# A change to a kernel

A Trainium2 kernel in Tile. Each change is traced through the code before it is run; then its result is given, and at the end why.

## The inputs

From the reference program:

~~~python
D_MODEL = 1024
BATCH = 1
SEQ = 512
DEPTH = 1
D_MIX = 2 * D_MODEL
D_ML = D_MIX // 2
N_ML_HEADS = 4
ML_HEAD_DIM = D_ML // N_ML_HEADS
QK_CONV = 4
ML_CHUNK = 128
D_CV = D_MIX - D_ML
CV_KERNEL = 31
N_IN = 2 * D_ML + D_ML + D_ML + 2 * N_ML_HEADS + 2 * D_CV
D_FF = ((8 * D_MODEL // 3 + 127) // 128) * 128
FFN_KERNEL = 3
N_MOD = 6
EPS = 1e-6
kernel_name = "hymba_style_mlstm_conformer_convffn_block"
_drawn_inputs = setup_inputs
def setup_inputs(seed: int = 0) -> dict:
    key = jax.random.key(seed)
    ks = jax.random.split(key, 24)
    def nrm(k, shape, scale):
        return jax.random.normal(k, shape, jnp.float32) * scale
    def gain(k, shape):
        return 1.0 + nrm(k, shape, 0.05)
    Ly = DEPTH
    fbias = jnp.linspace(3.0, 6.0, N_ML_HEADS, dtype=jnp.float32)[None, :] + nrm(ks[9], (Ly, N_ML_HEADS), 0.1)
    return {
        "x": nrm(ks[0], (BATCH, SEQ, D_MODEL), 1.0),
        "c": nrm(ks[1], (BATCH, D_MODEL), 1.0),
        "ada_w": nrm(ks[2], (Ly, D_MODEL, N_MOD * D_MODEL), 0.5 * D_MODEL ** -0.5),
        "ada_b": nrm(ks[3], (Ly, N_MOD * D_MODEL), 0.02),
        "mix_pre_g": gain(ks[4], (Ly, D_MODEL)),
        "mix_post_g": gain(ks[5], (Ly, D_MODEL)),
        "w_in": nrm(ks[6], (Ly, D_MODEL, N_IN), D_MODEL ** -0.5),
        "qk_conv_w": nrm(ks[7], (Ly, QK_CONV, 2 * D_ML), QK_CONV ** -0.5),
        "qk_conv_b": nrm(ks[8], (Ly, 2 * D_ML), 0.02),
        "igate_b": nrm(ks[10], (Ly, N_ML_HEADS), 0.1),
        "fgate_b": fbias,
        "ml_norm_g": gain(ks[11], (Ly, D_ML)),
        "cv_dw_w": nrm(ks[12], (Ly, CV_KERNEL, D_CV), CV_KERNEL ** -0.5),
        "cv_dw_b": nrm(ks[13], (Ly, D_CV), 0.02),
        "cv_ln_g": gain(ks[14], (Ly, D_CV)),
        "cv_ln_b": nrm(ks[15], (Ly, D_CV), 0.02),
        "w_out": nrm(ks[16], (Ly, D_MIX, D_MODEL), D_MIX ** -0.5),
        "ffn_pre_g": gain(ks[17], (Ly, D_MODEL)),
        "ffn_post_g": gain(ks[18], (Ly, D_MODEL)),
        "ffn_up": nrm(ks[19], (Ly, D_MODEL, 2 * D_FF), D_MODEL ** -0.5),
        "ffn_conv_w": nrm(ks[20], (Ly, FFN_KERNEL, 2 * D_FF), FFN_KERNEL ** -0.5),
        "ffn_conv_b": nrm(ks[21], (Ly, 2 * D_FF), 0.02),
        "ffn_down": nrm(ks[22], (Ly, D_FF, D_MODEL), D_FF ** -0.5),
    }
def setup_inputs(seed=0):
    import zlib
    import numpy as np
    out = dict(_drawn_inputs(seed))
    spreads = {}
    factors = {'mix_pre_g': 3.764,
     'mix_post_g': 3.507,
     'qk_conv_b': 64.0,
     'igate_b': 200.0,
     'ml_norm_g': 5.96,
     'cv_dw_b': 6.54,
     'cv_ln_g': 4.35,
     'cv_ln_b': 22.314,
     'ffn_pre_g': 3.004,
     'ffn_post_g': 3.99,
     'ffn_conv_b': 7.391}
    for name, (base, spread) in spreads.items():
        noise = np.random.default_rng([zlib.crc32(name.encode()), seed]).standard_normal(out[name].shape)
        drawn = base * np.exp(spread * noise) if base else spread * noise
        out[name] = __import__('jax').numpy.asarray(drawn.astype(out[name].dtype))
    for name, factor in factors.items():
        out[name] = (out[name] * factor).astype(out[name].dtype)
    return out
~~~

## The kernel

This version passes the check below. Parts that the changes do not touch are left out, as marked.

~~~python
from contextlib import ExitStack, contextmanager
import numpy as np
import concourse.bass as bass
import concourse.tile as tile
from concourse import mybir
from concourse._compat import with_exitstack
from concourse.masks import make_identity
F32 = mybir.dt.float32
F32R = mybir.dt.float32r
BF16 = mybir.dt.bfloat16
AF = mybir.ActivationFunctionType
ALU = mybir.AluOpType
PSUM = bass.MemoryType.PSUM
P = 128
D = 1024
T = 512
KT = D // P
NT = T // P
H = 4
DH = 256
DFF = 2816
NF = DFF // P
CK = 31
LATER = 100000
EPS = 1e-6
SLOTS = 44
ADAS = 2
SIDE = 5
WARM = (3, 8, 8, 2, 10)
CVS = 4
WSLOTS = 20
RAWS = 2
VEC = {}
# ... lines 34 to 41 left out
NVEC = _n
MIX = [*range(6), *range(8, 14), 6, 7, 14, 15]
@with_exitstack
def decoder_layer(ctx, tc, w_glu0, x, c, adaT, vecs, w_glu, w_qko, w_v0, w_v, w_out, w_up, w_down, out):
    nc = tc.nc
    V, S, G, PE = nc.vector, nc.scalar, nc.gpsimd, nc.tensor
    const = ctx.enter_context(tc.tile_pool(name="const", bufs=1))
    slots = ctx.enter_context(tc.tile_pool(name="slots", bufs=SLOTS))
    wpool = ctx.enter_context(tc.tile_pool(name="wpool", bufs=WSLOTS))
    raws = ctx.enter_context(tc.tile_pool(name="raws", bufs=RAWS))
    upool = ctx.enter_context(tc.tile_pool(name="upool", bufs=1))
    dram = ctx.enter_context(tc.tile_pool(name="dram", bufs=1, space=bass.MemoryType.DRAM))
    adas = ctx.enter_context(tc.tile_pool(name="adas", bufs=ADAS))
    small = ctx.enter_context(tc.tile_pool(name="small", bufs=6))
    psum = ctx.enter_context(tc.tile_pool(name="psum", bufs=1, space=PSUM))
    early_pool = tc.tile_pool(name="early", bufs=2)
    early_raws = early_pool.__enter__()
    @contextmanager
    def in_order():
        traced = nc.cur_bb.bb.instructions
        first = traced[-1]
        yield
        a = next(i for i in reversed(range(len(traced))) if traced[i] is first) + 1
        last = {}
        for ins in traced[a:]:
            if ins.engine in (V.engine, S.engine, G.engine):
                if ins.engine in last:
                    tc.add_manual_dep(ins, last[ins.engine].name, mybir.DependencyInfo(mybir.DependencyClass.NoSync, mybir.DependencyReason.DATA),
                                      reason="program order")
                last[ins.engine] = ins
    def slot(name, dt=F32):
        return slots.tile([P, T], dt, tag="t", name=name)
    def mmbank(name):
        return psum.tile([P, T], F32, tag="mm", bufs=4, name=name)
    def atbank(name):
        return psum.tile([P, T], F32, tag="at", bufs=2, name=name)
    cspool = tc.tile_pool(name="cspool", bufs=1, space=PSUM)
    cps = cspool.__enter__().tile([P, D], F32, name="cps")
    cvpool = []
    def cvbank(name):
        return cvpool[0].tile([P, T], F32, tag="cv", name=name)
    ident = const.tile([P, P], F32, name="ident")
    make_identity(nc, ident)
    ones = const.tile([P, P], F32, name="ones")
    V.memset(ones, 1.0)
    tri = const.tile([P, P], F32, name="tri")
    G.affine_select(out=tri, in_=ones, pattern=[[1, P]], compare_op=ALU.is_ge, fill=0.0, base=0, channel_multiplier=-1)
    cmask = const.tile([P, P], F32, name="cmask")
    V.memset(cmask, 0.0)
    G.affine_select(out=cmask, in_=cmask, pattern=[[1, P]], compare_op=ALU.is_ge, fill=1e30, base=0, channel_multiplier=-1)
    zero = const.tile([P, 1], F32, name="zero")
    V.memset(zero, 0.0)
    mhalf = const.tile([P, NT], F32, name="mhalf")
    V.memset(mhalf, -0.5)
    vec = const.tile([P, NVEC], F32, name="vec")
    cb = const.tile([P, D], F32, name="cb")
    crow = slots.tile([P, T], F32, tag="t", name="crow"), slots.tile([P, T], F32, tag="t", name="crow")
    for hf in range(2):
        nc.sync.dma_start(crow[hf][:1, :], c[hf * T : (hf + 1) * T].rearrange("(a n) -> a n", a=1))
    xn = [[slot(f"xn{tt}_{hf}") for hf in range(2)] for tt in range(NT)]
    def x_load(tts):
        for tt in tts:
            for hf in range(2):
                (nc.scalar if hf else nc.sync).dma_start(xn[tt][hf], x[tt * P : (tt + 1) * P, hf * T : (hf + 1) * T])
    x_load(range(2))
    FIRST = VEC["mix_pre_g"][1]
    def vcol(name, i):
        a = VEC[name][0] + i
        return vec[:, a : a + 1]
    def vcols(name, i, n):
        a = VEC[name][0] + i
        return vec[:, a : a + n]
    first_silu = const.tile([P, 1], F32, name="first_silu")
    S.activation(first_silu, zero, AF.Silu)
    for hf in range(2):
# ... lines 117 to 119 left out
    mod = const.tile([P, 48], F32, name="mod")
    spare = []
    cvw = const.tile([P, CK * KT], F32, name="cvw")
    ghalf = const.tile([P, KT], F32, name="ghalf")
    def ada_block(i, behind):
        if i % 6 < 4 and 24 <= i < 40:
            r = spare[0][:, 2 * (i % 6) : 2 * (i % 6) + 2, :].rearrange("p j t -> p (j t)")
        else:
            r = adas.tile([P, D], F32, tag="ada", name=f"ada_{i}")
        nc.scalar.dma_start(r, adaT[i // 2][:, (i % 2) * D : (i % 2 + 1) * D])
        junk = small.tile([P, D], BF16, tag="junk", bufs=1, name=f"junk_{i}")
        t = V.scalar_tensor_tensor(out=junk, in0=r, scalar=1.0, in1=cb, op0=ALU.mult, op1=ALU.mult, accum_out=mod[:, i : i + 1])
        tc.add_manual_dep(t.ins, behind.ins.name, mybir.DependencyInfo(mybir.DependencyClass.NoSync, mybir.DependencyReason.DATA),
                          reason="order on VectorE")
    def ada_done(a, b):
        V.tensor_tensor(out=mod[:, a:b], in0=mod[:, a:b], in1=vcols("ada_b", a, b - a), op=ALU.add)
    def w_split(src, name, pool=None, tag="w", eng=None):
        n = src.shape[1]
        pool = pool or wpool
        hi = pool.tile([P, T], F32R, tag=tag, name=f"{name}h")
        lo = pool.tile([P, T], F32R, tag=tag, name=f"{name}l")
        S.activation(hi[:, :n], src, AF.Copy)
        (eng or G).tensor_tensor(out=lo[:, :n], in0=src, in1=hi[:, :n].bitcast(F32), op=ALU.subtract)
        return hi, lo
    def w_load(view, name, pool=None, tag="w"):
        n = view.shape[1]
        r = raws.tile([P, 2048], F32, tag="raw", name=name)
        nc.sync.dma_start(r[:, :n], view)
        return [w_split(r[:, a : min(a + T, n)], f"{name}_{a}", pool, tag) for a in range(0, n, T)]
    def blk(pieces, b):
        hi, lo = pieces[b // 4]
        a = (b % 4) * P
        return hi[:, a : a + P], lo[:, a : a + P]
    def mm3(ps, a, b, start, stop, again=False):
        for i, (l, r) in enumerate(((a[0], b[0]), (a[0], b[1]), (a[1], b[0]))):
            PE.matmul(ps, l, r, start=start and i == 0, stop=stop and i == 2, skip_group_check=again)
    def colsum(acc, n, name):
        ps = atbank(name)
        for i in range(n // P):
            PE.matmul(ps[:, i : i + 1], acc[:, i * P : (i + 1) * P], ones[:, :1], start=True, stop=True)
        return ps
    def bcast(col, n, name, bank=atbank):
        ps = bank(name)
        for i in range(n // P):
            PE.matmul(ps[:, i * P : (i + 1) * P], col[:, i : i + 1].to_broadcast([P, P]), ident, start=True, stop=True)
        return ps
    def rms_bcast(ps, n, scale, name, bank=atbank):
        m = n // P
        t = small.tile([P, NT], F32, tag="rt", name=f"{name}_t")
        V.tensor_scalar(out=t[:, :m], in0=ps[:, :m], scalar1=scale, scalar2=EPS, op0=ALU.mult, op1=ALU.add)
        r = small.tile([P, NT], F32, tag="rr", name=f"{name}_r")
        G.tensor_tensor(out=r[:, :m], in0=t[:, :m], in1=mhalf[:, :m], op=ALU.pow)
        return bcast(r, n, f"{name}_b", bank)
    def rms_factor(acc, n, scale, name):
        return rms_bcast(colsum(acc, n, f"{name}_s"), n, scale, name)
    RD = float(D) ** 0.5
    first = []
    def first_load(k):
        r = (raws if k % 4 < 2 else early_raws).tile([P, 2048], F32, tag="raw", name=f"ada{k}")
        for i in range(2):
            nc.sync.dma_start(r[:, i * D : (i + 1) * D], adaT[k][:, i * D : (i + 1) * D])
        first.append(r)
    first_load(0)
    nc.sync.dma_start(vec[:, :FIRST], vecs[:, :FIRST])
    def turn_x(j, tt):
        PE.transpose(xT_ps[j][:, tt * P : (tt + 1) * P], xn[tt][j // NT][:, j % NT * P : (j % NT + 1) * P], ident)
    xT_ps = [mmbank(f"xT{j}") if j % 6 < 4 else atbank(f"xT{j}") for j in range(KT)]
    def x_scale(tt, xs):
        for hf in range(2):
            if hf or tt == NT - 1:
                S.activation(xn[tt][hf], xn[tt][hf], AF.Identity, scale=xs[:, 1:])
            else:
                V.tensor_scalar(out=xn[tt][hf], in0=xn[tt][hf], scalar1=xs[:, 1:], scalar2=None, op0=ALU.mult)
            for i in range(NT if hf == 0 else 2):
                turn_x(NT * hf + i, tt)
    def keep_busy(n, j=5):
        for _ in range(n):
            PE.transpose(xT_ps[j][:, 3 * P :], ident, ident)
# ... lines 198 to 202 left out
    for tt in range(NT):
        xsq = small.tile([P, 2], F32, tag="adap", name=f"xsq{tt}")
        V.scalar_tensor_tensor(out=xjunks[1], in0=xn[tt][1], scalar=1.0, in1=xn[tt][1], op0=ALU.mult, op1=ALU.mult, accum_out=xsq[:, 1:])
        S.activation(xjunks[0], xn[tt][0], AF.Square, accum_out=xsq[:, :1])
        xs = small.tile([P, 2], F32, tag="gsk", name=f"xs{tt}")
# ... lines 208 to 217 left out
    bp1 = const.tile([P, KT], F32, name="bp1")
    G.tensor_scalar(out=bp1, in0=vcols("ada_b", 0, 2 * KT).rearrange("p (j two) -> p j two", two=2)[:, :, 0], scalar1=1.0, scalar2=None,
                    op0=ALU.add)
    g32 = const.tile([P, KT], F32, name="g32")
    G.tensor_scalar(out=g32, in0=vcols("mix_pre_g", 0, KT), scalar1=RD, scalar2=None, op0=ALU.mult)
    xr = [slot(f"xr{j}") for j in range(KT)]
    for j in range(6, KT):
        for tt in range(NT):
# ... lines 226 to 228 left out
    def x_out(j, eng):
        if eng is S:
            S.activation(xr[j], xT_ps[j], AF.Copy)
        else:
            V.tensor_copy(xr[j], xT_ps[j])
    def u_tiles(name):
        hi = upool.tile([P, KT, T], F32R, tag="uh", name=f"{name}h")
        lo = upool.tile([P, KT, T], F32R, tag="ul", name=f"{name}l")
        return hi, lo, [(hi[:, j, :], lo[:, j, :]) for j in range(KT)]
    _, _, u = u_tiles("u")
    def make_u(j, src, n, gs, sh, rb, hi, lo, name):
        t = slots.tile([P, T], F32, tag="t", name=f"{name}t")[:, :n]
        V.scalar_tensor_tensor(out=t, in0=src, scalar=gs, in1=rb, op0=ALU.mult, op1=ALU.mult)
        S.activation(hi, t, AF.Identity, bias=sh)
        V.scalar_tensor_tensor(out=lo, in0=t, scalar=sh, in1=hi.bitcast(F32), op0=ALU.add, op1=ALU.subtract)
# ... lines 244 to 246 left out
    def glu_weights(i):
        glu_w[i] = w_load(w_glu[i], f"wglu{i}")
    banks0 = [mmbank(f"glu{i}") if i < 4 else atbank(f"glu{i}") for i in range(G0)]
    def part_sum(k, i):
        if i == 0:
            parts[k] = small.tile([P, 2], F32, tag="adap", name=f"adap{k}"), small.tile([P, 2], F32, tag="gsk", name=f"gsk{k}")
        part = parts[k][0]
        junk = small.tile([P, D], BF16, tag="junk", bufs=1, name=f"junk{k}_{i}")
        V.scalar_tensor_tensor(out=junk, in0=first[k][:, i * D : (i + 1) * D], scalar=1.0, in1=cps, op0=ALU.mult, op1=ALU.mult,
                               accum_out=part[:, i : i + 1])
    def part_gains(k):
        part, gsk = parts[k]
        V.tensor_scalar(out=gsk[:, :1], in0=part[:, :1], scalar1=bp1[:, k : k + 1], scalar2=g32[:, k : k + 1], op0=ALU.add, op1=ALU.mult)
        V.tensor_scalar(out=gsk[:, 1:], in0=part[:, 1:], scalar1=vcol("ada_b", 2 * k + 1), scalar2=None, op0=ALU.add)
    parts = {}
    rows0 = {}
    def w_rows(k):
        rows0[k] = adas.tile([P, D], F32, tag="ada", name=f"wglu0_{k}")
        nc.sync.dma_start(rows0[k][:, : G0 * P], w_glu0[k])
    def w_part(k, a, n):
        wk.append(w_split(rows0[k][:, a : a + n], f"wglu0_{k}_{a}"))
    def glu_pass(ps, i, p):
        a, b = ((0, 0), (1, 0), (0, 1))[p]
        PE.matmul(ps, blk(wk, i)[a], u[k][b], start=k == 0 and p == 0, stop=k == KT - 1 and p == 1)
    for k in range(KT):
# ... lines 272 to 281 left out
        hi, lo = u[k]
        if k == 0:
# ... lines 284 to 292 left out
            w_part(k, T, (G0 - 4) * P)
            V.tensor_scalar(out=xr[0], in0=xT_ps[0], scalar1=sc, scalar2=sh, op0=ALU.mult, op1=ALU.add)
            for j, eng in ((6, S), (4, V), (7, S), (5, S)):
                x_out(j, eng)
            G.tensor_tensor(out=lo, in0=xr[k], in1=hi.bitcast(F32), op=ALU.subtract)
            for i, p in ((0, 0), (1, 0), (0, 1), (2, 0), (1, 1), (3, 0), (2, 1), (4, 0), (3, 1), (5, 0), (4, 1), (5, 1)):
                glu_pass(banks0[i], i, p)
            for i, ps in enumerate(banks0):
                glu_pass(ps, i, 2)
        else:
            w_part(k, 0, T)
            w_part(k, T, (G0 - 4) * P)
# ... lines 305 to 307 left out
            sc, sh = parts[k][1][:, :1], parts[k][1][:, 1:]
            S.activation(hi, xr[k], AF.Identity, scale=sc, bias=sh)
            S.activation(xr[k], xr[k], AF.Identity, scale=sc, bias=sh)
            (V if k == KT - 1 else G).tensor_tensor(out=lo, in0=xr[k], in1=hi.bitcast(F32), op=ALU.subtract)
            if k < KT - 1:
                for p in range(3):
                    for i, ps in enumerate(banks0):
                        glu_pass(ps, i, p)
            else:
                for i, ps in enumerate(banks0):
                    glu_pass(ps, i, 0)
# ... lines 319 to 331 left out
    vpool = ctx.enter_context(tc.tile_pool(name="vpool", bufs=2))
    cvs = ctx.enter_context(tc.tile_pool(name="cvs", bufs=CVS))
    cvpool.append(ctx.enter_context(tc.tile_pool(name="cvpool", bufs=2, space=PSUM)))
    cvx = [None] * KT
    def glu_gate(i):
        t = slot(f"gt{i}")
        S.activation(t, glu_ps[i, 1], AF.Tanh, scale=0.5)
        V.scalar_tensor_tensor(out=t, in0=t, scalar=1.0, in1=glu_ps[i, 0], op0=ALU.add, op1=ALU.mult)
        cvx[i] = t
    def proj(ps, pieces, off):
        for k in range(KT):
            mm3(ps, blk(pieces, off + k), u[k], k == 0, k == KT - 1)
# ... lines 344 to 353 left out
    gz = const.tile([P, NT, 2 * H], F32, name="gz")
    GB = 2 * H
    def make_v(h):
        n = DH + (0 if h else GB)
        wv = []
        for q in range(0, KT, 4):
            r = raws.tile([P, 2048], F32, tag="raw", name=f"wv{h}_{q}")
            nc.sync.dma_start(r[:, : 4 * n], w_v[h - 1, q // 4] if h else w_v0[q // 4])
            if h:
                for i in range(2):
                    hi, lo = w_split(r[:, i * 2 * n : (i + 1) * 2 * n], f"wv{h}_{q + i}")
                    wv += [(hi[:, :n], lo[:, :n]), (hi[:, n:], lo[:, n:])]
            else:
                wv += [tuple(w[:, :n] for w in w_split(r[:, i * n : (i + 1) * n], f"wv{h}_{q + i}")) for i in range(4)]
        va = vpool.tile([P, 2 * T + 8], F32, tag="vh", name=f"v{h}").rearrange("p (c n) -> p c n", c=NT)
# ... lines 369 to 371 left out
        for tt, ps in enumerate(banks):
# ... lines 373 to 380 left out
    def conv4(ps, i, name):
        t = slot(f"{name}c")
        w = lambda tap: vcol("qk_conv_w", tap * 16 + i)
        S.activation(t, ps, AF.Identity, bias=vcol("qk_conv_b", i), scale=w(3))
        for d in range(1, 4):
            last_e[0] = V.scalar_tensor_tensor(out=t[:, d:], in0=ps[:, : T - d], scalar=w(3 - d), in1=t[:, d:], op0=ALU.mult, op1=ALU.add)
        S.activation(t, t, AF.Silu)
        return t
    hy = [None] * (2 * KT)
    heads = {}
    def head_load(h):
        pieces = []
        for part in range(3):
            pieces += w_load(w_qko[3 * h + part], f"wqko{h}_{part}")
        heads[h] = (pieces, [], [], [])
# ... lines 396 to 410 left out
    def attention(h):
        _, qs, ks, so = heads[h]
# ... lines 413 to 420 left out
        ssq = small.tile([P, NT], F32, tag="ssq", name=f"ssq{h}")
        dm = small.tile([P, NT], F32, tag="dm", name=f"dm{h}")
        hn = [slot(f"hn{h}_{i}") for i in range(2)]
        for tt in range(NT):
# ... lines 425 to 428 left out
            junk = small.tile([P, DH], BF16, tag="junk2", bufs=2, name=f"junko{h}_{tt}")
# ... lines 430 to 435 left out
        rd = small.tile([P, NT], F32, tag="rd", name=f"rd{h}")
        fac = small.tile([P, NT], F32, tag="fac", name=f"fac{h}")
# ... lines 438 to 443 left out
        for tt in range(NT):
# ... lines 445 to 459 left out
    for _ in make_v(0):
        pass
    def g16(name):
        return const.tile([P, NT, H], F32, name=name)
    fpre = gz[:, :, H : 2 * H]
    fa, fe, fu, fl, fr, lf = (g16(f"g_{i}") for i in ("fa", "fe", "fu", "fl", "fr", "lf"))
# ... lines 466 to 474 left out
    OFF = [0, 512, 896, 1152]
    NS = [T - cc * P for cc in range(NT)]
    PLACE = [(0, 0), (1, 0), (2, 0), (1, 384)]
    def head_tiles(name, dt, three=None):
        three = three or [slots.tile([P, T], dt, tag="t", name=f"{name}{i}") for i in range(3)]
        return [three[s][:, a : a + n] for (s, a), n in zip(PLACE, NS)]
    E = [None] * H
    LO = 32
    Mhl = const.tile([P, T], F32R, name="Mhl")
    G.memset(Mhl.bitcast(F32), 0.0)
    pick = const.tile([P, H], F32R, name="pick")
# ... lines 486 to 488 left out
    def make_E(h):
        mb = atbank(f"Mb{h}")
        PE.matmul(mb, pick[:, h : h + 1].to_broadcast([P, P]), Mhl, start=True, stop=True)
        md = slot(f"Md{h}")
        V.tensor_tensor(out=md.rearrange("p (t m) -> p t m", t=NT), in0=mb.rearrange("p (t m) -> p t m", t=NT),
                        in1=cmask[:, None, :].to_broadcast([P, NT, P]), op=ALU.add)
        E[h] = head_tiles(f"E{h}", F32)
        for cc in range(NT):
            b = ga[:, cc, h : h + 1]
            S.activation(E[h][cc][:, :P], md[:, cc * P : (cc + 1) * P], AF.Exp, bias=b, scale=-1.0)
            if cc < NT - 1:
                S.activation(E[h][cc][:, P:], mb[:, (cc + 1) * P :], AF.Exp, bias=b, scale=-1.0)
# ... lines 501 to 505 left out
    for d in range(NT):
        PE.matmul(fv[:, d:, :], ones if d else tri, lf[:, : NT - d, :], start=d == 0, stop=d == NT - 1)
    Fc, ga = g16("Fc"), g16("ga")
    V.tensor_copy(Fc, fv)
# ... lines 510 to 513 left out
    for tt in range(NT):
        PE.transpose(aps[:H, tt * P : (tt + 1) * P], ga[:, tt, :], ident)
    Mr = slot("Mr")[:H, :]
    V.tensor_tensor_scan(out=Mr, data0=aps[:H, :], data1=zero[:H, :].to_broadcast([H, T]), initial=0.0, op0=ALU.max, op1=ALU.max)
    S.activation(Mhl[:H, :], Mr, AF.Copy)
# ... lines 519 to 522 left out
    for tt in range(NT):
# ... lines 524 to 529 left out
    RD = float(D) ** 0.5
    gains = const.tile([P, 4 * KT], F32, name="gains")
    rows_d = [dram.tile([D], F32, tag=f"row{i}", name=f"row_d{i}") for i in range(4)]
    def send_rows(a, n, queue=nc.scalar):
        ps = mmbank(f"gT{a}") if a == KT else atbank(f"gT{a}")
        PE.transpose(ps[:n, :P], gains[:, a : a + n], ident)
        t = slot(f"gTs{a}")[:, :P]
        V.tensor_copy(t[:n, :], ps[:n, :P])
        for i in range(n // KT):
            queue.dma_start(rows_d[a // KT + i].rearrange("(j p) -> j p", p=P), t[i * KT : (i + 1) * KT, :])
    def row(i, make, name, queue=nc.scalar):
        rows = make(name) if make is not cvtile else [make(f"{name}r{hf}") for hf in range(2)]
        for hf, r in enumerate(rows):
            queue.dma_start(r, rows_d[i][hf * T : (hf + 1) * T].partition_broadcast(P))
        return rows
    def gain(i, first, g):
        V.scalar_tensor_tensor(out=gains[:, i * KT : (i + 1) * KT], in0=mod[:, first : first + KT], scalar=RD, in1=vcols(g, 0, KT),
                               op0=ALU.mult, op1=ALU.mult)
    x1_d = [[dram.tile([P, T], F32, tag=f"x1d{tt}_{hf}", name=f"x1d{tt}_{hf}") for hf in range(2)] for tt in range(NT)]
    def cvtile(name):
        return cvs.tile([P, T], F32, tag="cvs", name=name)
    def sq_sum(src, col, name):
        junk = small.tile([P, T], BF16, tag="junk", bufs=1, name=f"{name}junk")
        S.activation(junk, src, AF.Square, accum_out=col)
    last_factor = [None]
    def token_factor(sq, name):
        t = small.tile([P, 1], F32, tag="tt", name=f"{name}t")
        last_factor[0] = V.tensor_scalar(out=t, in0=sq[:, :1], scalar1=sq[:, 1:2], scalar2=D * EPS, op0=ALU.add, op1=ALU.add)
        r = small.tile([P, 1], F32, tag="tr", name=f"{name}r")
        G.tensor_tensor(out=r, in0=t, in1=mhalf[:, :1], op=ALU.pow)
        return r
    def tok(tt):
        return slice(tt * P, (tt + 1) * P)
    KA = 8
    sc2 = mod[:, 24:40].rearrange("p (j two) -> p j two", two=2)
    msq = const.tile([P, 2 * NT], F32, name="msq")
    def wo_rows(hf, g):
        return w_load(w_out[hf, g], f"wo{hf}_{g}")
    mixa = [mmbank(f"mixa{tt}") for tt in range(NT)]
    def mix_first(n):
        if n % 4 == 0:
            wo[0] = wo_rows(0, n // 4)
        k = MIX[n]
        for tt, ps in enumerate(mixa):
            mm3(ps, (hy[k][0][:, tok(tt)], hy[k][1][:, tok(tt)]), wo[0][n % 4], n == 0, n == 2 * KT - 1)
    ys = [None] * KT
    ysum = const.tile([P, T], F32, name="ysum")
    ysq = const.tile([P, T], F32, name="ysq")
    def behind(ins, anchor):
        tc.add_manual_dep(ins.ins, anchor.ins.name, mybir.DependencyInfo(mybir.DependencyClass.NoSync, mybir.DependencyReason.DATA),
                          reason="order on an engine")
    def conv_tile(j, every=CK):
# ... lines 582 to 585 left out
        for d in range(1, SIDE + 1):
            t = cvs.tile([P, T], F32, tag="cvs", name=f"cs{j}_{d}")
# ... lines 588 to 614 left out
    FREE = 5
    tc.cur_priority += LATER
    for j in range(FREE):
        for _ in conv_tile(j):
            pass
    tc.cur_priority -= LATER
    def taps():
        for j in range(FREE, KT):
            yield from conv_tile(j, 5)
            yield
    paced = taps()
    def pace():
        tc.cur_priority += LATER
        next(paced, None)
        tc.cur_priority -= LATER
    def norm_mean():
        tot = cvbank("ytot")
        PE.matmul(tot, ones, ysum, start=True, stop=True)
        dm = cvtile("ydm")
        V.scalar_tensor_tensor(out=dm, in0=tot, scalar=-1.0 / P, in1=ysum, op0=ALU.mult, op1=ALU.add)
        S.activation(dm, dm, AF.Square, scale=KT**-0.5)
        V.tensor_tensor(out=ysq, in0=ysq, in1=dm, op=ALU.add)
        for j in range(KT):
            V.scalar_tensor_tensor(out=ys[j], in0=tot, scalar=-1.0 / D, in1=ys[j], op0=ALU.mult, op1=ALU.add)
    yr = []
    def norm_sums():
        yr.append(colsum(ysq, T, "ry_s"))
    def norm_rows():
        yb = rms_bcast(yr[0], T, 1.0 / D, "ry", cvbank)
        for j in range(KT):
            V.tensor_tensor(out=ys[j], in0=ys[j], in1=yb, op=ALU.mult)
            S.activation(ys[j], ys[j], AF.Silu, bias=vcol("cv_ln_b", j), scale=vcol("cv_ln_g", j))
            hi, lo = slot(f"yh{j}", F32R), slot(f"yl{j}", F32R)
            S.activation(hi, ys[j], AF.Copy)
            V.tensor_tensor(out=lo, in0=ys[j], in1=hi.bitcast(F32), op=ALU.subtract)
            hy[KT + j] = (hi, lo)
    for h in range(H - 1):
# ... lines 652 to 684 left out
        if h < H - 2:
            turns = steps
        else:
            for _ in steps:
                pass
# ... lines 690 to 718 left out
    for _ in steps:
        pass
    spare.append(upool.tile([P, KT, T], F32, tag="ul", name="spare"))
# ... lines 722 to 724 left out
    for n in range(10, 2 * KT):
        mix_first(n)
        if n == 10:
            send_rows(0, KT)
    mg = [slot(f"mg{tt}") for tt in range(NT)]
    x1 = [[slot(f"x1_{tt}_{hf}") for hf in range(2)] for tt in range(NT)]
    wide1 = vpool.tile([P, 2 * T + 8], F32, tag="vh", name="g1r")
    g1r = row(0, lambda n: [wide1[:, :T], wide1[:, T : 2 * T]], "g1")
    for tt in range(NT):
        for hf in range(2):
            nc.scalar.dma_start(x1[tt][hf], x[tok(tt), hf * T : (hf + 1) * T])
    for tt, ps in enumerate(mixa):
        V.tensor_tensor(out=mg[tt], in0=ps, in1=g1r[0], op=ALU.mult)
        sq_sum(ps, msq[:, 2 * tt : 2 * tt + 1], f"mixa{tt}")
    banks = [atbank(f"mixb{tt}") if tt < 2 else cvbank(f"mixb{tt}") for tt in range(NT)]
    for n_, k in enumerate(MIX[:KA]):
        if n_ % 4 == 0:
            wo = wo_rows(1, n_ // 4)
        for tt, ps in enumerate(banks):
# ... lines 744 to 748 left out
    HT = T // 2
    u2h = upool.tile([P, 2, KT, HT], F32R, tag="uh", name="u2h")
    u2l = upool.tile([P, 2, KT, HT], F32R, tag="ul", name="u2l")
    uns = {}
    def chain_sums(tt):
        ps = banks[tt]
        sq_sum(ps, msq[:, 2 * tt + 1 : 2 * tt + 2], f"mixb{tt}")
        un = adas.tile([P, D], F32, tag="ada", name=f"un{tt}")
        uns[tt] = [un[:, :T], un[:, T:]]
        V.tensor_tensor(out=uns[tt][1], in0=ps, in1=g1r[1], op=ALU.mult)
        return token_factor(msq[:, 2 * tt : 2 * tt + 2], f"rm{tt}")
    def chain_x(tt, r):
        xsq = small.tile([P, 2], F32, tag="xsq", name=f"xsq{tt}")
        for hf, m in enumerate((mg[tt], uns[tt][1])):
            V.scalar_tensor_tensor(out=x1[tt][hf], in0=m, scalar=r, in1=x1[tt][hf], op0=ALU.mult, op1=ALU.add)
            sq_sum(x1[tt][hf], xsq[:, hf : hf + 1], f"x1_{tt}_{hf}")
        for hf, un in enumerate(uns[tt]):
            V.tensor_tensor(out=un, in0=x1[tt][hf], in1=gs2r[hf], op=ALU.mult)
        return token_factor(xsq, f"rf{tt}")
    def chain_u(tt, r):
        for hf, un in enumerate(uns[tt]):
            V.scalar_tensor_tensor(out=un, in0=un, scalar=r, in1=sh2r[hf], op0=ALU.mult, op1=ALU.add)
    turned = {}
    def turn_tile(tt):
        turned[tt] = [atbank(f"xT{tt}_{hf}") for hf in range(2)]
        for tp, un in zip(turned[tt], uns[tt]):
            for i in range(NT):
                PE.transpose(tp[:, i * P : (i + 1) * P], un[:, i * P : (i + 1) * P], ident)
    def turn_out(tt):
        for hf, tp in enumerate(turned[tt]):
            js = slice(NT * hf, NT * (hf + 1))
            part = tp.rearrange("p (j t) -> p j t", j=NT)
            hi, lo = (z[:, tt // 2, js, (tt % 2) * P : (tt % 2 + 1) * P] for z in (u2h, u2l))
            S.activation(hi, part, AF.Copy)
            last_lo[0] = V.tensor_tensor(out=lo, in0=part, in1=hi.bitcast(F32), op=ALU.subtract)
    def mix_last(tt, a, b):
        for n_, k in enumerate(MIX[KA:]):
            if a <= n_ < b:
                mm3(banks[tt], (hy[k][0][:, tok(tt)], hy[k][1][:, tok(tt)]), wo[n_], False, n_ == 2 * KT - KA - 1)
    def raw_up(i):
        r = raws.tile([P, 2048], F32, tag="raw", name=f"wup{i}")
        nc.sync.dma_start(r, w_up[i])
        up_w[i] = []
        return r
    def up_split(i, r, pool, tag):
        q = len(up_w[i])
        up_w[i].append(w_split(r[:, q * T : (q + 1) * T], f"wup{i}_{q * T}", pool, tag, V))
    NE = 3
    early = []
    def up_half(th, i, only=None):
        for half, ps in enumerate(early[i]):
            if only not in (None, half):
                continue
            for k in range(KT):
                mm3(ps[:, th * HT : (th + 1) * HT], blk(up_w[i], half * KT + k), (u2h[:, th, k, :], u2l[:, th, k, :]), k == 0, k == KT - 1)
# ... lines 804 to 810 left out
    with in_order():
        for tt in range(3):
# ... lines 813 to 840 left out
        up_split(2, raw2, wpool, "w")
        early.append([cvbank(f"up2_{half}") for half in range(2)])
        up_half(0, 2, 0)
        turn_tile(3)
# ... lines 845 to 850 left out
    for tt in range(NT):
        for hf in range(2):
            nc.scalar.dma_start(x1_d[tt][hf], x1[tt][hf])
    def halves(z):
        return z.rearrange("p (h t) -> p h t", h=2)
    def conv3(ps, i, name):
        t = cvtile(f"{name}c")
        w = lambda tap: vcol("ffn_conv_w", tap * 44 + i)
        S.activation(t, ps, AF.Identity, bias=vcol("ffn_conv_b", i), scale=w(2))
        for d in range(1, 3):
            V.scalar_tensor_tensor(out=t[:, d:], in0=ps[:, : T - d], scalar=w(2 - d), in1=t[:, d:], op0=ALU.mult, op1=ALU.add)
        return t
    JP = NF // 2
    GJ = 4
    AT = [3, 5, 6, 7, 9, 10, 11, 13, 14, 15, 17]
    spill = {q: dram.tile([P, JP * T], F32, tag=f"spill{q}", name=f"spill{q}") for q in ("t1", "t2", "t3", "t4", "s34", "a22")}
    sums = {}
    def weight_load(j):
        sums[j] = [slot(f"b{j}_{q}") for q in range(4)]
        for q, t in enumerate(sums[j]):
            behind(nc.scalar.dma_start(t, w_down[j][:, q * T : (q + 1) * T]), anchor[0])
    def weight_sums(j):
        b11, b12, b21, b22 = sums[j]
        V.tensor_tensor(out=b11, in0=b12, in1=b11, op=ALU.subtract)
        G.tensor_tensor(out=b12, in0=b22, in1=b12, op=ALU.subtract)
        V.tensor_tensor(out=b22, in0=b22, in1=b11, op=ALU.subtract)
        G.tensor_tensor(out=b21, in0=b21, in1=b22, op=ALU.subtract)
    def weight_store(j):
        for q, t in zip(("t1", "t3", "t4", "t2"), sums.pop(j)):
            behind(nc.scalar.dma_start(spill[q][:, j * T : (j + 1) * T], t), anchor[0])
    af, asum = [], []
    anchor = [None]
    def split_f(src, name, wide):
        if wide:
            hl = vpool.tile([P, 2 * T + 8], F32R, tag="vh", name=name)
            hi, lo = hl[:, :T], hl[:, T : 2 * T]
        else:
            hi, lo = slot(f"{name}h", F32R), slot(f"{name}l", F32R)
        S.activation(hi, src, AF.Copy)
        V.tensor_tensor(out=lo, in0=src, in1=hi.bitcast(F32), op=ALU.subtract)
        return hi, lo
    for i in range(NF):
        if i < NE:
            pa, pg = early[i]
        else:
            pieces = w_load(w_up[i], f"wup{i}")
            if i in AT:
                weight_load(AT.index(i))
            if i in (4, 8, 12, 16):
                ada_block(38 + i // 2, last_lo[0])
# ... lines 901 to 903 left out
                gain(3, 40, "ffn_post_g")
            if i == 20:
                send_rows(3 * KT, KT)
                wide = adas.tile([P, D], F32, tag="ada", name="g2r")
                g2r = row(3, lambda n: [wide[:, :T], wide[:, T:]], "g2")
            both = []
            for half in range(2):
                ps = mmbank(f"up{i}_{half}")
                for k in range(KT):
                    mm3(halves(ps), blk(pieces, half * KT + k), (u2h[:, :, k, :], u2l[:, :, k, :]), k == 0, k == KT - 1)
                both.append(ps)
            pa, pg = both
        a = conv3(pa, i, f"fa{i}")
        g = conv3(pg, NF + i, f"fg{i}")
        anchor[0] = S.activation(g, g, AF.Silu)
        if i % 2 == 0:
            x_, r_ = slot(f"fx{i}"), slot(f"fr{i}")
        cs = slice(i % 2 * HT, (i % 2 + 1) * HT)
        V.tensor_tensor(out=x_[:, cs], in0=a[:, :HT], in1=g[:, :HT], op=ALU.mult)
        V.tensor_tensor(out=r_[:, cs], in0=a[:, HT:], in1=g[:, HT:], op=ALU.mult)
        if i % 2:
            y_, q_ = slot(f"fy{i}"), slot(f"fq{i}")
            G.tensor_tensor(out=y_[:, :HT], in0=r_[:, :HT], in1=r_[:, HT:], op=ALU.add)
            G.tensor_tensor(out=y_[:, HT:], in0=y_[:, :HT], in1=x_[:, :HT], op=ALU.subtract)
            G.tensor_tensor(out=q_[:, :HT], in0=x_[:, :HT], in1=r_[:, :HT], op=ALU.subtract)
            G.tensor_tensor(out=q_[:, HT:], in0=x_[:, HT:], in1=y_[:, HT:], op=ALU.subtract)
            af.append(split_f(x_, f"fx{i}", i == 1))
            asum.append(split_f(y_, f"fy{i}", i == 1))
            j = i // 2
            nc.scalar.dma_start(spill["s34"][:, j * T : (j + 1) * T], q_)
            nc.scalar.dma_start(spill["a22"][:, j * HT : (j + 1) * HT], r_[:, HT:])
        if i - 1 in AT:
            weight_store(AT.index(i - 1))
        if i in AT:
            weight_sums(AT.index(i))
    fsq = const.tile([P, 2 * NT], F32, name="fsq")
    banks = [[None, None] for _ in range(NT)]
    for tt, hf, make in [(2, 1, atbank), (3, 1, atbank), (0, 0, cvbank), (1, 0, cvbank), (0, 1, mmbank), (1, 1, mmbank), (2, 0, mmbank), (3, 0, mmbank)]:
        banks[tt][hf] = make(f"dn{tt}_{hf}")
    turn, at = [0], [0]
    ring = [upool.tile([P, KT, T], F32, tag=tag, name=f"ring{tag}").rearrange("p j t -> p (j t)") for tag in ("uh", "ul")]
    rings = [z[:, a : a + 2048] for a in (0, 2048) for z in ring]
    def product(weights, left, th, hf, name, js=range(JP), start=False, by_tile=JP):
        late = []
        for a in range(js.start, js.stop, GJ):
            m = min(GJ, js.stop - a)
            r = rings[at[0] % len(rings)] if at[0] > 1 else raws.tile([P, 2048], F32, tag="raw", name=f"{name}_{a}")
            at[0] += 1
            nc.sync.dma_start(r[:, : m * T].rearrange("p (j n) -> p j n", j=m), weights(a, a + m))
            for n in range(m):
                j = a + n
                turn[0] += 1
                w = w_split(r[:, n * T : (n + 1) * T], f"{name}_{j}", eng=V if turn[0] % 2 else G)
                if j < by_tile:
                    for q in range(2):
                        piece(left(j), q, w, banks[2 * th + q][hf], start and j == 0, j == js.stop - 1)
                else:
                    late.append((j, w))
        return late
    def piece(left, q, w, ps, start, stop):
        hi, lo, off = left
        ts = slice(off + q * P, off + (q + 1) * P)
        mm3(ps, (hi[:, ts], lo[:, ts]), w, start, stop, True)
    def plain(q):
        return lambda a, b: w_down[a:b, :, q * T : (q + 1) * T].rearrange("j p n -> p j n")
    def summed(q):
        return lambda a, b: spill[q][:, a * T : b * T].rearrange("p (j n) -> p j n", j=b - a)
    def keep(th, hf, name, make=cvtile):
        out = [make(f"{name}{q}") for q in range(2)]
        for q, t in enumerate(out):
            S.activation(t, banks[2 * th + q][hf], AF.Copy)
        return out
    def put(kept, th, hf):
        for q, t in enumerate(kept):
            ps = banks[2 * th + q][hf]
            V.tensor_tensor(out=ps, in0=ps, in1=t, op=ALU.add)
    def back(q, a, n, name):
        t = slot(f"{name}r")
        nc.scalar.dma_start(t[:, :n], spill[q][:, a : a + n])
        hi, lo = slot(f"{name}h", F32R), slot(f"{name}l", F32R)
        S.activation(hi[:, :n], t[:, :n], AF.Copy)
        G.tensor_tensor(out=lo[:, :n], in0=t[:, :n], in1=hi[:, :n].bitcast(F32), op=ALU.subtract)
        return hi, lo
    def back_a22(a):
        return back("a22", a * HT, min(T, (JP - a) * HT), f"a22_{a}")
    product(plain(0), lambda j: (*af[j], 0), 1, 1, "p1", start=True)
    p1 = keep(1, 1, "kp1")
    product(plain(2), lambda j: (*af[j], HT), 0, 0, "p2", start=True)
    put(p1, 0, 0)
    product(summed("t2"), lambda j: (*asum[j], HT), 1, 1, "p6")
    u2 = keep(1, 1, "ku2")
    s34 = [back("s34", j * T, T, f"s34_{j}") for j in range(JP)]
    product(summed("t1"), lambda j: (*asum[j], 0), 0, 1, "p5", start=True)
    p5 = keep(0, 1, "kp5")
    a22 = [back_a22(0)]
    product(summed("t3"), lambda j: (*s34[j], 0), 1, 1, "p7")
    u3 = keep(1, 1, "ku3", slot)
    put(p5, 1, 1)
    t4 = summed("t4")
    product(t4, lambda j: (*a22[0], 0), 1, 0, "p4a", range(1), start=True)
    put(u3, 1, 0)
    a22 += [back_a22(a) for a in range(2, JP, 2)]
    product(plain(3), lambda j: (*s34[j], HT), 0, 1, "p3")
    put(u2, 0, 1)
    res, xr = {}, {}
    def x1_load(tt):
        for hf in range(2):
            xr[tt, hf] = cvtile(f"xr{tt}_{hf}")
            nc.sync.dma_start(xr[tt, hf], x1_d[tt][hf])
    def square(tt, hf):
        sq_sum(banks[tt][hf], fsq[:, 2 * tt + hf : 2 * tt + hf + 1], f"dn{tt}_{hf}")
    def scaled(tt, hf):
        res[tt, hf] = slot(f"fo{tt}_{hf}")
        return V.tensor_tensor(out=res[tt, hf], in0=banks[tt][hf], in1=g2r[hf], op=ALU.mult)
    def finish(tt, r):
        for hf in (1, 0):
            z = res[tt, hf]
            V.scalar_tensor_tensor(out=z, in0=z, scalar=r, in1=xr[tt, hf], op0=ALU.mult, op1=ALU.add)
            nc.sync.dma_start(out[tok(tt), hf * T : (hf + 1) * T], z)
    def a22_left(j):
        return *a22[j // 2], j % 2 * HT
    late = product(t4, a22_left, 1, 0, "p4", range(1, JP), by_tile=JP - 4)
    for tt in range(2):
        x1_load(tt)
        for hf in range(2):
            square(tt, hf)
            scaled(tt, hf)
        finish(tt, token_factor(fsq[:, 2 * tt : 2 * tt + 2], f"ro{tt}"))
    for tt in range(2, NT):
        x1_load(tt)
        square(tt, 1)
        scaled(tt, 1)
    for tt in range(2, NT):
        for j, w in late:
            piece(a22_left(j), tt - 2, w, banks[tt][0], False, j == JP - 1)
        square(tt, 0)
        r = token_factor(fsq[:, 2 * tt : 2 * tt + 2], f"ro{tt}")
        behind(scaled(tt, 0), last_factor[0])
        finish(tt, r)
def _layout(i):
    f = lambda n: np.asarray(i[n])
    c_ = np.ascontiguousarray
    w_in = f("w_in")[0]
    def cols(w, n0):
        return w[:, n0 : n0 + P].reshape(-1, P, P).transpose(1, 0, 2)
    def tiles(w, starts, per):
        blocks = [cols(w, s).reshape(P, -1) for s in starts]
        return c_(np.stack([np.concatenate(blocks[a : a + per], 1) for a in range(0, len(blocks), per)]))
    vec = lambda v: v.reshape(-1, P).T
    taps = lambda w: np.concatenate([vec(r) for r in w], 1)
    gate_b = np.concatenate([f("igate_b")[0], f("fgate_b")[0]])
    ada_order = [b * KT + j for j in range(KT) for b in (1, 0)] + [2 * KT + j for j in range(KT)]
    ada_order += [b * KT + j for j in range(KT) for b in (4, 3)] + [5 * KT + j for j in range(KT)]
    adaT = f("ada_w")[0].T.reshape(48, P, D)[ada_order]
    vecs = {
        "ada_b": vec(f("ada_b")[0])[:, ada_order],
        "gate_b": np.broadcast_to(np.tile(gate_b, NT), (P, NT * 2 * H)),
        "qk_conv_w": taps(f("qk_conv_w")[0]), "cv_dw_w": taps(f("cv_dw_w")[0]), "ffn_conv_w": taps(f("ffn_conv_w")[0]),
    }
    vw = lambda w: c_(w.reshape(2, 4, P, -1).transpose(0, 2, 1, 3).reshape(2, P, -1))
    parts = [vecs[n] if n in vecs else vec(f(n)[0]) for n in VEC]
    qko = [(base + h * DH + e * P) for h in range(H) for base in (0, D, 3 * D) for e in range(2)]
    a0 = 4 * D + 2 * H
# ... lines 1067 to 1081 left out
def kernel(**inputs):
# ... lines 1083 to 1086 left out
    for name, a in _layout(inputs).items():
        arrays[f"in_{name}"] = a
        args.append(nc.dram_tensor(f"in_{name}", a.shape, mybir.dt.from_np(a.dtype), kind="ExternalInput").ap())
    out = nc.dram_tensor("out", (T, D), F32, kind="ExternalOutput").ap()
# ... lines 1091 to 1097 left out
~~~

## The check

Each version is built for the chip and then run in the instruction-level simulator with its race detector on. The run must end, and the outputs must be finite and agree with the reference within bounds. A version can fail by a data race, a semaphore race, a deadlock, NaN or inf, wrong values, a read of memory that it has not written, or a refusal by the build. The simulator fills memory that was never written with NaN and refuses most reads of bytes that still belong to an earlier tile. Tile gives a tile its slot at its first write; tiles of one tag take their slots in the order in which the code first writes them, while other ready work may be reordered; a deadlock over slots is found when the kernel is built. The race detector takes semaphore waits and drains, with what follows from them, as order. Queue order serves between TensorE's matmuls and transposes, except in the row-tile case below; on another engine it does not order a compute instruction's write after an earlier compute instruction's read, whatever the distance. It also counts as data races, when nothing orders them, two engines on one PSUM bank and 32-partition quadrant, reads included; two matmuls from different row tiles of one tiling mode into one bank and quadrant; and two Pool instructions in which different Q7 cores both read or both write the same 16 partitions, the cores being counted from each operand's start partition. A wait on an engine's compute instruction covers its earlier compute instructions. Most reads of SBUF or PSUM bytes last written under another tensor's name are refused, padding included.

## Change 1, to the kernel above

~~~diff
--- before.py
+++ after.py
@@ -23,7 +23,8 @@
 CK = 31
 LATER = 100000
 EPS = 1e-6
-SLOTS = 44
+SLOTS = 36
+SIDES = 8
 ADAS = 2
 SIDE = 5
 WARM = (3, 8, 8, 2, 10)
@@ -47,6 +48,7 @@
     V, S, G, PE = nc.vector, nc.scalar, nc.gpsimd, nc.tensor
     const = ctx.enter_context(tc.tile_pool(name="const", bufs=1))
     slots = ctx.enter_context(tc.tile_pool(name="slots", bufs=SLOTS))
+    sides = ctx.enter_context(tc.tile_pool(name="sides", bufs=SIDES))
     wpool = ctx.enter_context(tc.tile_pool(name="wpool", bufs=WSLOTS))
     raws = ctx.enter_context(tc.tile_pool(name="raws", bufs=RAWS))
     upool = ctx.enter_context(tc.tile_pool(name="upool", bufs=1))
@@ -71,6 +73,8 @@
                 last[ins.engine] = ins
     def slot(name, dt=F32):
         return slots.tile([P, T], dt, tag="t", name=name)
+    def side_tile(name):
+        return sides.tile([P, T], F32, tag="sd", name=name)
     def mmbank(name):
         return psum.tile([P, T], F32, tag="mm", bufs=4, name=name)
     def atbank(name):
@@ -334,7 +338,7 @@
     cvpool.append(ctx.enter_context(tc.tile_pool(name="cvpool", bufs=2, space=PSUM)))
     cvx = [None] * KT
     def glu_gate(i):
-        t = slot(f"gt{i}")
+        t = side_tile(f"gt{i}")
         S.activation(t, glu_ps[i, 1], AF.Tanh, scale=0.5)
         V.scalar_tensor_tensor(out=t, in0=t, scalar=1.0, in1=glu_ps[i, 0], op0=ALU.add, op1=ALU.mult)
         cvx[i] = t
@@ -533,7 +537,7 @@
     def send_rows(a, n, queue=nc.scalar):
         ps = mmbank(f"gT{a}") if a == KT else atbank(f"gT{a}")
         PE.transpose(ps[:n, :P], gains[:, a : a + n], ident)
-        t = slot(f"gTs{a}")[:, :P]
+        t = (side_tile if a == 3 * KT else slot)(f"gTs{a}")[:, :P]
         V.tensor_copy(t[:n, :], ps[:n, :P])
         for i in range(n // KT):
             queue.dma_start(rows_d[a // KT + i].rearrange("(j p) -> j p", p=P), t[i * KT : (i + 1) * KT, :])
@@ -727,7 +731,7 @@
         if n == 10:
             send_rows(0, KT)
     mg = [slot(f"mg{tt}") for tt in range(NT)]
-    x1 = [[slot(f"x1_{tt}_{hf}") for hf in range(2)] for tt in range(NT)]
+    x1 = [[side_tile(f"x1_{tt}_{hf}") for hf in range(2)] for tt in range(NT)]
     wide1 = vpool.tile([P, 2 * T + 8], F32, tag="vh", name="g1r")
     g1r = row(0, lambda n: [wide1[:, :T], wide1[:, T : 2 * T]], "g1")
     for tt in range(NT):
@@ -862,11 +866,11 @@
         return t
     JP = NF // 2
     GJ = 4
-    AT = [3, 5, 6, 7, 9, 10, 11, 13, 14, 15, 17]
+    AT = [3, 4, 5, 7, 8, 9, 11, 12, 13, 15, 16]
     spill = {q: dram.tile([P, JP * T], F32, tag=f"spill{q}", name=f"spill{q}") for q in ("t1", "t2", "t3", "t4", "s34", "a22")}
     sums = {}
     def weight_load(j):
-        sums[j] = [slot(f"b{j}_{q}") for q in range(4)]
+        sums[j] = [side_tile(f"b{j}_{q}") for q in range(4)]
         for q, t in enumerate(sums[j]):
             behind(nc.scalar.dma_start(t, w_down[j][:, q * T : (q + 1) * T]), anchor[0])
     def weight_sums(j):
@@ -880,8 +884,10 @@
             behind(nc.scalar.dma_start(spill[q][:, j * T : (j + 1) * T], t), anchor[0])
     af, asum = [], []
     anchor = [None]
-    def split_f(src, name, wide):
-        if wide:
+    def split_f(src, name, wide, home=None):
+        if home is not None:
+            hi, lo = home
+        elif wide:
             hl = vpool.tile([P, 2 * T + 8], F32R, tag="vh", name=name)
             hi, lo = hl[:, :T], hl[:, T : 2 * T]
         else:
@@ -904,8 +910,6 @@
                 gain(3, 40, "ffn_post_g")
             if i == 20:
                 send_rows(3 * KT, KT)
-                wide = adas.tile([P, D], F32, tag="ada", name="g2r")
-                g2r = row(3, lambda n: [wide[:, :T], wide[:, T:]], "g2")
             both = []
             for half in range(2):
                 ps = mmbank(f"up{i}_{half}")
@@ -917,18 +921,23 @@
         g = conv3(pg, NF + i, f"fg{i}")
         anchor[0] = S.activation(g, g, AF.Silu)
         if i % 2 == 0:
-            x_, r_ = slot(f"fx{i}"), slot(f"fr{i}")
+            make = side_tile if i > AT[-1] + 1 else slot
+            x_, r_ = make(f"fx{i}"), make(f"fr{i}")
         cs = slice(i % 2 * HT, (i % 2 + 1) * HT)
         V.tensor_tensor(out=x_[:, cs], in0=a[:, :HT], in1=g[:, :HT], op=ALU.mult)
         V.tensor_tensor(out=r_[:, cs], in0=a[:, HT:], in1=g[:, HT:], op=ALU.mult)
         if i % 2:
-            y_, q_ = slot(f"fy{i}"), slot(f"fq{i}")
+            y_, q_ = make(f"fy{i}"), make(f"fq{i}")
             G.tensor_tensor(out=y_[:, :HT], in0=r_[:, :HT], in1=r_[:, HT:], op=ALU.add)
             G.tensor_tensor(out=y_[:, HT:], in0=y_[:, :HT], in1=x_[:, :HT], op=ALU.subtract)
             G.tensor_tensor(out=q_[:, :HT], in0=x_[:, :HT], in1=r_[:, :HT], op=ALU.subtract)
             G.tensor_tensor(out=q_[:, HT:], in0=x_[:, HT:], in1=y_[:, HT:], op=ALU.subtract)
-            af.append(split_f(x_, f"fx{i}", i == 1))
-            asum.append(split_f(y_, f"fy{i}", i == 1))
+            home = [None, None]
+            if i == NF - 1:
+                ends = [adas.tile([P, D], F32R, tag="ada", name=f"f{q}{i}") for q in "xy"]
+                home = [(z[:, :T], z[:, T:]) for z in ends]
+            af.append(split_f(x_, f"fx{i}", i == 1, home[0]))
+            asum.append(split_f(y_, f"fy{i}", i == 1, home[1]))
             j = i // 2
             nc.scalar.dma_start(spill["s34"][:, j * T : (j + 1) * T], q_)
             nc.scalar.dma_start(spill["a22"][:, j * HT : (j + 1) * HT], r_[:, HT:])
@@ -947,7 +956,8 @@
         late = []
         for a in range(js.start, js.stop, GJ):
             m = min(GJ, js.stop - a)
-            r = rings[at[0] % len(rings)] if at[0] > 1 else raws.tile([P, 2048], F32, tag="raw", name=f"{name}_{a}")
+            turn_at = at[0] % (RAWS + len(rings))
+            r = raws.tile([P, 2048], F32, tag="raw", name=f"{name}_{a}") if turn_at < RAWS else rings[turn_at - RAWS]
             at[0] += 1
             nc.sync.dma_start(r[:, : m * T].rearrange("p (j n) -> p j n", j=m), weights(a, a + m))
             for n in range(m):
@@ -978,7 +988,7 @@
             ps = banks[2 * th + q][hf]
             V.tensor_tensor(out=ps, in0=ps, in1=t, op=ALU.add)
     def back(q, a, n, name):
-        t = slot(f"{name}r")
+        t = side_tile(f"{name}r")
         nc.scalar.dma_start(t[:, :n], spill[q][:, a : a + n])
         hi, lo = slot(f"{name}h", F32R), slot(f"{name}l", F32R)
         S.activation(hi[:, :n], t[:, :n], AF.Copy)
@@ -1008,7 +1018,7 @@
     res, xr = {}, {}
     def x1_load(tt):
         for hf in range(2):
-            xr[tt, hf] = cvtile(f"xr{tt}_{hf}")
+            xr[tt, hf] = side_tile(f"xr{tt}_{hf}")
             nc.sync.dma_start(xr[tt, hf], x1_d[tt][hf])
     def square(tt, hf):
         sq_sum(banks[tt][hf], fsq[:, 2 * tt + hf : 2 * tt + hf + 1], f"dn{tt}_{hf}")
@@ -1022,15 +1032,18 @@
             nc.sync.dma_start(out[tok(tt), hf * T : (hf + 1) * T], z)
     def a22_left(j):
         return *a22[j // 2], j % 2 * HT
-    late = product(t4, a22_left, 1, 0, "p4", range(1, JP), by_tile=JP - 4)
+    g2r = row(3, lambda n: [slot(f"{n}r{hf}") for hf in range(2)], "g2", nc.sync)
     for tt in range(2):
         x1_load(tt)
+    late = product(t4, a22_left, 1, 0, "p4", range(1, JP), by_tile=JP - 4)
+    for tt in range(2, NT):
+        x1_load(tt)
+    for tt in range(2):
         for hf in range(2):
             square(tt, hf)
             scaled(tt, hf)
         finish(tt, token_factor(fsq[:, 2 * tt : 2 * tt + 2], f"ro{tt}"))
     for tt in range(2, NT):
-        x1_load(tt)
         square(tt, 1)
         scaled(tt, 1)
     for tt in range(2, NT):
~~~

### Trace

1. The hunks, in order.
- `SLOTS = 36`, `SIDES = 8`: tag "t" falls from 44 to 36 tiles, and new pool "sides", tag "sd", gets 8 tiles of [P, T] F32.
- `side_tile` is the maker for "sd".
- `glu_gate`: eight `gt` tiles move to "sd".
- `send_rows`: only `gTs24` moves to "sd".
- `x1`: eight tiles move to "sd".
- `AT` is renumbered (last entry 16 instead of 17) and the `b` tiles move to "sd".
- `split_f` gains `home`. `g2r` leaves `adas`.
- From i = 18, `x_`, `r_`, `y_`, `q_` come from "sd". Row i = 21 keeps its pieces in two `adas` tiles.
- `product` cycles two `raws` tiles and four ring quarters.
- `back` loads into "sd", and so do the `xr` tiles.
- `g2r` becomes two "t" tiles loaded on `nc.sync` after p3. The `x1_load` calls move earlier.

2. Space. 36 + 8 = 44 tiles of 2 KiB, which equals the former 44. No other pool grows, so the total is unchanged.

3. "sd" before the FFN. The eight `gt` tiles fill the eight buffers with no wait. Their readers after `glu_gate` are in `conv_tile` (partly left out) and, as `ys[j]`, in `norm_mean` and `norm_rows`. The eight `x1` tiles are first written by `nc.scalar.dma_start(x1[tt][hf], ...)`, which stands after `for n in range(10, 2 * KT)`. Those mixes read `hy[KT + j]`, made in `norm_rows` from `ys`, so the convolutions precede the `x1` tiles in code. The release of a `gt` tile needs no later "sd" tile, so nothing cycles.

4. "t" around the mixing. `hy` holds 16 pairs, 32 tiles, all read again by the second half's `mm3(banks[tt], ...)` in `mix_last` or by the `MIX[:KA]` loop. The four `mg` tiles bring it to 36 exactly. `gTs0` is one earlier tile, released after its copies to `rows_d`, and it is traced before `mg`. Formerly 32 + 4 + 8 (`x1`) = 44, so the new numbers mirror the old.

5. Is there a tighter moment during head 3? After the convolutions the old pool offered `norm_rows` and attention its 44 less the `gt` tiles, which `norm_rows` still reads as `ys`, and now 36. `norm_rows` ends with 12 tiles of heads 0 to 2 plus 16 of its own, 28, leaving 8 for whatever of head 3 is live. `attention` and the interleaving are left out in part, so this sum cannot be formed. The printed lines show no overflow, but the doubt stays open.

6. "sd" in the FFN. i = 3 loads b0 (4 tiles), with `anchor[0]` already set by the Silu of i = 2. i = 4 loads b1 (8 in use) and ends with `weight_store(0)`. i = 5 loads b2 into b0's buffers, behind a store issued earlier. A middle trip, i = 9, loads b5 after b3 was stored at the end of i = 8. The last, i = 16, loads b10, with b8 stored at i = 14. i = 17 stores b10 through `i - 1 in AT`. Every load index gets its sums in its own trip and its store in the next, so all eleven columns of the spills are written.

7. Rows 18 to 21 use nine "sd" tiles: x18, r18, y19, q19, gTs24, x20, r20, y21, q21. The ninth reuses a row 18 or 19 tile, whose readers (the GpSimd sums and differences, the splits and the spill DMAs) were traced in trip 19. `make` is set on the even trip and read on the odd one, so `y_` and `q_` follow `x_`. The boundary `i > 17` matches the end of the `b` tiles.

8. "t" in the FFN. j = 0 sits in `vpool` and j = 10 in `adas`, so j = 1..9 hold 4 tiles each. At i = 17: 7 × 4 = 28 kept, plus x, r, y, q = 32, plus four new pieces = 36. It fits exactly. At i = 19 the transients are in "sd" and the four pieces take the tiles of row 17's transients: 36 again. At i = 21 no "t" tile is taken.

9. `adas` has two buffers. `g2r` formerly held one to the end, and that line is removed. The last printed `ada_block` trip is i = 16, whose tiles end at their VectorE product. The two `ends` tiles therefore get both buffers. They are F32R, [P, D], the same byte size, and each half is wholly written by `S.activation(hi, ...)` and the VectorE subtract before matmuls read it.

10. Do the `s34` backs deadlock? They need 11 × 2 = 22 "t" tiles. p2 frees `af`, 18 of them; before the change 20 + 4 spare were available. So `s34_9` and `s34_10` must wait for `asum`, whose last reader is p5, traced after the backs. p5 takes `raws` or ring space and "w" tiles, and none from "t"; `kp5` takes "cvs", where `kp1` is already released by `put(p1, 0, 0)`, leaving 2 + 2 = 4. p5 reads neither `s34` nor `a22`. Waiting tiles of tag "t" do not hold back p5's work on other tags, so `asum[1]` onward is released and the two backs proceed. p7, the first reader of `s34`, follows.

11. "sd" there: eleven `s34` sources over eight buffers. The first nine pairs have room after p2, so their sources are released. Sources 9 and 10 wait in two buffers and `a22_0` in a third. No cycle closes.

12. After p5 "t" holds 22 (`s34`) + 2 (`a22[0]`) + 2 (`ku3`), then ten more for `a22` = 36. `put(u3, 1, 0)` frees two, and `g2r` takes two. p3 then frees 22, enough for the eight `fo` tiles.

13. `product`. `turn_at` runs 0, 1 on `raws`, 2..5 on `rings[0..3]`, then 6 % 6 = 0 on `raws` again. The index stays in 0..3. Each fresh `raws` tile waits for the splits of the one two uses before, and a reused ring quarter has its split readers tracked by tile. Each DMA writes `m * T` columns and the splits read only n < m.

14. `g2r`. `row` passes the lambda, gets two tiles, and both are fully written by broadcast. `rows_d[3]` is written at i = 20 on `nc.scalar` and read on `nc.sync`. The Trainium skill says two DMAs are ordered only by a completion wait; `rows_d[3]` is a tracked DRAM tile, so that wait is generated. The same covers `x1_d` to `xr`. The eight `xr` tiles equal the pool's eight, and the earlier "sd" users end with the `a22` splits, which p4 needs anyway. Both `g2r` tiles and `xr` are DMA-loaded before `scaled` and `finish` read them.

15. Legality. The new side tiles are SBUF F32 operands of the same ops, GpSimd touches no PSUM, and no PSUM bank or arithmetic operand changes.

16. Weighing. No race, unwritten read or value change is found. The riskiest new access is the `s34_9` first write into a full "t" tag, closed by `product(summed("t1"), ...)`, which takes no "t" tile. The residue is the unseen head 3 peak in step 5, a possible build-time slot deadlock. A pass is forecast, with that reservation.

Verdict before the run: it passes the check (chance of passing: 69 in 100).

### Result

The version passed the check.

## Why change 1 passed

A near version deadlocked:

~~~text
DeadlockException: Deadlock detected!
Tile gTs24_6329 (needed by I-6330, InstTensorCopy from kernel.py::541) is waiting for a slot of tag 't' of pool 'slots' (bufs=36); all of that tag's slots are held by fx11h_5505, fx11l_5506, fx13h_5717, fx13l_5718, fx15h_5913, fx15l_5914, fx17h_6117, fx17l_6118, fx19h_6299, fx19l_6300, fx3h_4689, fx3l_4690, fx5h_4901, fx5l_4902, fx7h_5097, fx7l_5098, fx9h_5309, fx9l_5310, fy11h_5509, fy11l_5510, fy13h_5721, fy13l_5722, fy15h_5917, fy15l_5918, fy17h_6121, fy17l_6122, fy19h_6303, fy19l_6304, fy3h_4693, fy3l_4694, fy5h_4905, fy5l_4906, fy7h_5101, fy7l_5102, fy9h_5313, fy9l_5314.
[cut]
~~~

From that version to this one:

~~~diff
--- before.py
+++ after.py
@@ -538,5 +538,5 @@
         ps = mmbank(f"gT{a}") if a == KT else atbank(f"gT{a}")
         PE.transpose(ps[:n, :P], gains[:, a : a + n], ident)
-        t = slot(f"gTs{a}")[:, :P]
+        t = (side_tile if a == 3 * KT else slot)(f"gTs{a}")[:, :P]
         V.tensor_copy(t[:n, :], ps[:n, :P])
         for i in range(n // KT):
@@ -911,6 +911,4 @@
             if i == 20:
                 send_rows(3 * KT, KT)
-                wide = adas.tile([P, D], F32, tag="ada", name="g2r")
-                g2r = row(3, lambda n: [wide[:, :T], wide[:, T:]], "g2")
             both = []
             for half in range(2):
@@ -937,7 +935,6 @@
             home = [None, None]
             if i == NF - 1:
-                ring = [upool.tile([P, KT, T], F32, tag=tag, name=f"ring{tag}").rearrange("p j t -> p (j t)") for tag in ("uh", "ul")]
-                ends = [ring[1][:, 2048 + n * T : 2048 + (n + 1) * T].bitcast(F32R) for n in range(4)]
-                home = [ends[:2], ends[2:]]
+                ends = [adas.tile([P, D], F32R, tag="ada", name=f"f{q}{i}") for q in "xy"]
+                home = [(z[:, :T], z[:, T:]) for z in ends]
             af.append(split_f(x_, f"fx{i}", i == 1, home[0]))
             asum.append(split_f(y_, f"fy{i}", i == 1, home[1]))
@@ -954,5 +951,6 @@
         banks[tt][hf] = make(f"dn{tt}_{hf}")
     turn, at = [0], [0]
-    rings = [ring[0][:, :2048], ring[1][:, :2048], ring[0][:, 2048:]]
+    ring = [upool.tile([P, KT, T], F32, tag=tag, name=f"ring{tag}").rearrange("p j t -> p (j t)") for tag in ("uh", "ul")]
+    rings = [z[:, a : a + 2048] for a in (0, 2048) for z in ring]
     def product(weights, left, th, hf, name, js=range(JP), start=False, by_tile=JP):
         late = []
@@ -1035,4 +1033,5 @@
     def a22_left(j):
         return *a22[j // 2], j % 2 * HT
+    g2r = row(3, lambda n: [slot(f"{n}r{hf}") for hf in range(2)], "g2", nc.sync)
     for tt in range(2):
         x1_load(tt)
~~~

The tightest place is trip i = 20. Each odd row from i = 3 to i = 19 keeps four "t" tiles (`fx..h`, `fx..l`, `fy..h`, `fy..l`), so 9 × 4 = 36 = `SLOTS`. They are read by the products after the loop, so nothing frees one earlier.

`send_rows(3 * KT, KT)` runs at i = 20 and needs a tile for `gTs24`. `t = (side_tile if a == 3 * KT else slot)(f"gTs{a}")[:, :P]` takes it from "sd", where the `b` tiles have been stored and room returns.

The near version had `slot(f"gTs{a}")`. Its message names `gTs24_6329`, needed by I-6330, InstTensorCopy, waiting for tag 't' with bufs=36, and lists exactly those 36 holders. The printed part does not show the rest of the cycle. Likely it closes through PSUM: `gT24` keeps one of the two "at" banks until that copy reads it, while p1 needs both for `dn2_1` and `dn3_1`, and p1 and the later products are what free the holders.

The deciding rule, that a tile waits for a slot of its tag and a circular wait stops the build, comes from the message; the counts come from the code. The other 't' peaks fit, as the passing build confirms.

On a chip. No chip run of this version is shown, and a pass in the simulator leaves that open.

The trace in hindsight. Steps 7 and 8 together decided it. Step 8 counts "36 again" at i = 19 and finds that no "t" tile is taken at i = 21; step 7 places `gTs24` in "sd". They were not joined: step 16 names `s34_9` as the riskiest access, though the demand at i = 20 is the one the near version died on.

Recounted: 7 × 4 + 4 + 4 = 36 at i = 17; 22 tiles for `s34` against 18 freed by p2; 22 + 2 + 2 + 10 = 36 at most after p5.

Step 5 rested on left-out parts of `attention` and the interleaving; the pass settles that no slot deadlock arises there. Step 3 leaned on `conv_tile`, partly left out.

To carry over. When a pool is cut so that long-lived tiles fill its tag exactly, list every later first write in that tag before the first release, including small helper tiles such as a row-sending copy, and check that each has been moved elsewhere or, like `s34_9`, can wait for a slot without closing a circular wait.
